# Pacing of deferred elementwise work inside the projection units, and the output projection's use of it

A Trainium2 kernel in Tile, reviewed for correctness before it was run.

## The reference

~~~python
import jax, jax.numpy as jnp
from jax import lax
import numpy as np
D_MODEL = 1024
BATCH = 1
SEQ = 512
DEPTH = 2
A_HEADS = 4
A_HEAD_DIM = 128
D_A = A_HEADS * A_HEAD_DIM
CHUNK = 128
B_GROUPS = 4
D_B = D_MODEL - D_A
B_CONV = 3
D_IN_AB = 2 * D_A + 3 * D_B
D_RNN = D_MODEL
LRU_HEADS = 8
LRU_HEAD_DIM = D_RNN // LRU_HEADS
C_CONV = 4
LRU_C = 8.0
N_GROUPS = 4
EXPERTS_PER_GROUP = 8
N_EXPERTS = N_GROUPS * EXPERTS_PER_GROUP
TOP_K = 2
D_EXPERT = 512
MOE_BLOCK = 128
N_EVEN = (DEPTH + 1) // 2
N_ODD = DEPTH // 2
EPS = 1e-6
kernel_name = "hybrid_gmlp_shortconv_rglru_hmoe"
def rms_norm(x, g):
    xf = x.astype(jnp.float32)
    y = xf * lax.rsqrt(jnp.mean(jnp.square(xf), axis=-1, keepdims=True) + EPS)
    return y.astype(x.dtype) * g
def layer_norm(x, g):
    xf = x.astype(jnp.float32)
    mu = jnp.mean(xf, axis=-1, keepdims=True)
    var = jnp.mean(jnp.square(xf - mu), axis=-1, keepdims=True)
    return ((xf - mu) * lax.rsqrt(var + EPS)).astype(x.dtype) * g
def causal_conv(x, w):
    k_width = w.shape[0]
    t_len = x.shape[1]
    xp = jnp.pad(x, ((0, 0), (k_width - 1, 0), (0, 0)))
    y = xp[:, 0:t_len] * w[0]
    for k in range(1, k_width):
        y = y + xp[:, k:k + t_len] * w[k]
    return y
def mixer_ab(h, w_in, a_ln_g, a_ws, a_ws_b, b_conv_w, w_out):
    bsz, t_len, _ = h.shape
    z = h @ w_in
    u, v, gate_b, gate_c, xb = jnp.split(
        z, [D_A, 2 * D_A, 2 * D_A + D_B, 2 * D_A + 2 * D_B], axis=-1)
    u = jax.nn.gelu(u)
    v = layer_norm(jax.nn.gelu(v), a_ln_g)
    vc = v.reshape(bsz, t_len // CHUNK, CHUNK, A_HEADS, A_HEAD_DIM)
    causal = jnp.tril(jnp.ones((CHUNK, CHUNK), dtype=bool))
    ws = jnp.where(causal, a_ws, 0.0)
    mixed = jnp.einsum('hts,bcshd->bcthd', ws, vc) + a_ws_b.T[:, :, None]
    y_a = u * mixed.reshape(bsz, t_len, D_A)
    y_b = gate_b * causal_conv(gate_c * xb, b_conv_w)
    return jnp.concatenate([y_a, y_b], axis=-1) @ w_out
def mixer_rglru(h, w_in, conv_w, conv_b, w_a, b_a, w_x, b_x, lam, w_out):
    bsz, t_len, _ = h.shape
    gate, xr = jnp.split(h @ w_in, [D_RNN], axis=-1)
    gate = jax.nn.gelu(gate)
    xr = causal_conv(xr, conv_w) + conv_b
    xh = xr.reshape(bsz, t_len, LRU_HEADS, LRU_HEAD_DIM)
    r = jax.nn.sigmoid(jnp.einsum('bthi,hij->bthj', xh, w_a).reshape(bsz, t_len, D_RNN) + b_a)
    i = jax.nn.sigmoid(jnp.einsum('bthi,hij->bthj', xh, w_x).reshape(bsz, t_len, D_RNN) + b_x)
    log_a = (LRU_C * r.astype(jnp.float32)) * jax.nn.log_sigmoid(lam.astype(jnp.float32))
    a = jnp.exp(log_a)
    b = jnp.sqrt(-jnp.expm1(2.0 * log_a)) * (i * xr).astype(jnp.float32)
    def combine(left, right):
        a_l, b_l = left
        a_r, b_r = right
        return a_l * a_r, a_r * b_l + b_r
    _, hseq = lax.associative_scan(combine, (a, b), axis=1)
    return (gate * hseq.astype(h.dtype)) @ w_out
def hierarchical_moe(h, w_rg, b_rg, w_re, b_re, w_gate, w_up, w_down):
    bsz, t_len, d = h.shape
    n_tok = bsz * t_len
    xt = h.reshape(n_tok, d)
    g_logits = (xt @ w_rg + b_rg).astype(jnp.float32)
    g_idx = jnp.argmax(g_logits, axis=-1)
    g_prob = jnp.take_along_axis(jax.nn.softmax(g_logits, axis=-1), g_idx[:, None], axis=-1)
    e_logits = (xt @ w_re + b_re).astype(jnp.float32).reshape(n_tok, N_GROUPS, EXPERTS_PER_GROUP)
    e_sel = jnp.take_along_axis(e_logits, g_idx[:, None, None], axis=1)[:, 0]
    top_val, top_idx = lax.top_k(e_sel, TOP_K)
    gates = g_prob * jax.nn.softmax(top_val, axis=-1)
    expert_ids = g_idx[:, None].astype(jnp.int32) * EXPERTS_PER_GROUP + top_idx.astype(jnp.int32)
    n_slots = n_tok * TOP_K
    n_blocks = -(-n_slots // MOE_BLOCK) + N_EXPERTS
    flat_e = expert_ids.reshape(n_slots)
    flat_tok = jnp.repeat(jnp.arange(n_tok, dtype=jnp.int32), TOP_K)
    flat_g = gates.reshape(n_slots)
    order = jnp.argsort(flat_e)
    sorted_e = flat_e[order]
    counts = jnp.bincount(flat_e, length=N_EXPERTS)
    starts = jnp.cumsum(counts) - counts
    padded = (counts + MOE_BLOCK - 1) // MOE_BLOCK * MOE_BLOCK
    pad_ends = jnp.cumsum(padded)
    pad_starts = pad_ends - padded
    dest = pad_starts[sorted_e] + (jnp.arange(n_slots, dtype=jnp.int32) - starts[sorted_e])
    slot_tok = jnp.full((n_blocks * MOE_BLOCK,), n_tok, jnp.int32).at[dest].set(flat_tok[order])
    slot_g = jnp.zeros((n_blocks * MOE_BLOCK,), jnp.float32).at[dest].set(flat_g[order])
    block_e = jnp.minimum(
        jnp.searchsorted(pad_ends, jnp.arange(n_blocks, dtype=jnp.int32) * MOE_BLOCK, side='right'),
        N_EXPERTS - 1)
    x_pad = jnp.concatenate([xt, jnp.zeros((1, d), xt.dtype)], axis=0)
    def expert_block(args):
        tok_b, g_b, e = args
        xb = x_pad[tok_b]
        hid = jax.nn.silu(xb @ w_gate[e]) * (xb @ w_up[e])
        return (hid @ w_down[e]) * g_b[:, None].astype(xb.dtype)
    y = lax.map(expert_block, (slot_tok.reshape(n_blocks, MOE_BLOCK),
                               slot_g.reshape(n_blocks, MOE_BLOCK), block_e))
    out = jax.ops.segment_sum(y.reshape(-1, d), slot_tok, num_segments=n_tok + 1)[:n_tok]
    return out.reshape(bsz, t_len, d)
def setup_inputs(seed: int = 0) -> dict:
    key = jax.random.key(seed)
    ks = jax.random.split(key, 26)
    def nrm(k, shape, scale):
        return jax.random.normal(k, shape, jnp.float32) * scale
    a8 = jax.random.uniform(ks[17], (N_ODD, D_RNN), jnp.float32, 0.9, 0.999)
    a_base = a8 ** (1.0 / LRU_C)
    c_lambda = jnp.log(a_base) - jnp.log1p(-a_base)
    return {
        "x": nrm(ks[0], (BATCH, SEQ, D_MODEL), 1.0),
        "norm_mix_g": 1.0 + nrm(ks[1], (DEPTH, D_MODEL), 0.05),
        "norm_ffn_g": 1.0 + nrm(ks[2], (DEPTH, D_MODEL), 0.05),
        "norm_final_g": 1.0 + nrm(ks[3], (D_MODEL,), 0.05),
        "ab_w_in": nrm(ks[4], (N_EVEN, D_MODEL, D_IN_AB), D_MODEL ** -0.5),
        "a_ln_g": 1.0 + nrm(ks[5], (N_EVEN, D_A), 0.05),
        "a_ws": nrm(ks[6], (N_EVEN, A_HEADS, CHUNK, CHUNK), CHUNK ** -0.5),
        "a_ws_b": 1.0 + nrm(ks[7], (N_EVEN, A_HEADS, CHUNK), 0.1),
        "b_conv_w": nrm(ks[8], (N_EVEN, B_CONV, D_B), B_CONV ** -0.5),
        "ab_w_out": nrm(ks[9], (N_EVEN, D_A + D_B, D_MODEL), (D_A + D_B) ** -0.5),
        "c_w_in": nrm(ks[10], (N_ODD, D_MODEL, 2 * D_RNN), D_MODEL ** -0.5),
        "c_conv_w": nrm(ks[11], (N_ODD, C_CONV, D_RNN), C_CONV ** -0.5),
        "c_conv_b": nrm(ks[12], (N_ODD, D_RNN), 0.01),
        "c_w_a": nrm(ks[13], (N_ODD, LRU_HEADS, LRU_HEAD_DIM, LRU_HEAD_DIM), LRU_HEAD_DIM ** -0.5),
        "c_b_a": nrm(ks[14], (N_ODD, D_RNN), 0.01),
        "c_w_x": nrm(ks[15], (N_ODD, LRU_HEADS, LRU_HEAD_DIM, LRU_HEAD_DIM), LRU_HEAD_DIM ** -0.5),
        "c_b_x": nrm(ks[16], (N_ODD, D_RNN), 0.01),
        "c_lambda": c_lambda,
        "c_w_out": nrm(ks[18], (N_ODD, D_RNN, D_MODEL), D_RNN ** -0.5),
        "moe_w_rg": nrm(ks[19], (DEPTH, D_MODEL, N_GROUPS), D_MODEL ** -0.5),
        "moe_b_rg": nrm(ks[20], (DEPTH, N_GROUPS), 0.01),
        "moe_w_re": nrm(ks[21], (DEPTH, D_MODEL, N_EXPERTS), D_MODEL ** -0.5),
        "moe_b_re": nrm(ks[22], (DEPTH, N_EXPERTS), 0.01),
        "moe_w_gate": nrm(ks[23], (DEPTH, N_EXPERTS, D_MODEL, D_EXPERT), D_MODEL ** -0.5),
        "moe_w_up": nrm(ks[24], (DEPTH, N_EXPERTS, D_MODEL, D_EXPERT), D_MODEL ** -0.5),
        "moe_w_down": nrm(ks[25], (DEPTH, N_EXPERTS, D_EXPERT, D_MODEL), D_EXPERT ** -0.5),
    }
def reference(x, norm_mix_g, norm_ffn_g, norm_final_g,
              ab_w_in, a_ln_g, a_ws, a_ws_b, b_conv_w, ab_w_out,
              c_w_in, c_conv_w, c_conv_b, c_w_a, c_b_a, c_w_x, c_b_x, c_lambda, c_w_out,
              moe_w_rg, moe_b_rg, moe_w_re, moe_b_re, moe_w_gate, moe_w_up, moe_w_down):
    for layer in range(DEPTH):
        idx = layer // 2
        h = rms_norm(x, norm_mix_g[layer])
        if layer % 2 == 0:
            x = x + mixer_ab(h, ab_w_in[idx], a_ln_g[idx], a_ws[idx], a_ws_b[idx],
                             b_conv_w[idx], ab_w_out[idx])
        else:
            x = x + mixer_rglru(h, c_w_in[idx], c_conv_w[idx], c_conv_b[idx], c_w_a[idx],
                                c_b_a[idx], c_w_x[idx], c_b_x[idx], c_lambda[idx], c_w_out[idx])
        h = rms_norm(x, norm_ffn_g[layer])
        x = x + hierarchical_moe(h, moe_w_rg[layer], moe_b_rg[layer], moe_w_re[layer],
                                 moe_b_re[layer], moe_w_gate[layer], moe_w_up[layer],
                                 moe_w_down[layer])
    return rms_norm(x, norm_final_g)
_drawn_inputs = setup_inputs
def setup_inputs(seed=0):
    import zlib
    import numpy as np
    out = dict(_drawn_inputs(seed))
    spreads = {}
    factors = {'c_b_a': 31.624, 'c_b_x': 8.0, 'moe_b_rg': 6.356, 'moe_b_re': 3.293}
    for name, (base, spread) in spreads.items():
        noise = np.random.default_rng([zlib.crc32(name.encode()), seed]).standard_normal(out[name].shape)
        drawn = base * np.exp(spread * noise) if base else spread * noise
        out[name] = __import__('jax').numpy.asarray(drawn.astype(out[name].dtype))
    for name, factor in factors.items():
        out[name] = (out[name] * factor).astype(out[name].dtype)
    return out
~~~

## The kernel before

This version read memory that it had not written, or went out of bounds:

~~~text
RuntimeError: Attempt to read data for sbuf tensor y_5926 (id: 838) accessed memory that's potentially conflicting with
  - w_4889 (line 91, id: 684)
~~~

Parts that the change does not touch are left out, as marked.

~~~python
from collections import deque
from contextlib import ExitStack
import concourse.bass as bass
import concourse.tile as tile
from concourse import mybir
from concourse._compat import with_exitstack
F32 = mybir.dt.float32
F32R = mybir.dt.float32r
BF = mybir.dt.bfloat16
I32 = mybir.dt.int32
AF = mybir.ActivationFunctionType
OP = mybir.AluOpType
AX = mybir.AxisListType
ENG = mybir.EngineType
P = 128
T = 512
NT = 4
D = 1024
NJ = 8
NE = 32
CAP = 64
NPAIR = NE // 2
NQ = NPAIR // 2
NOV = 16
NPT = NPAIR + NOV // 2
EPS = 1e-6
RING = 9
BIG = 1.0e6
@with_exitstack
def hybrid_trunk(ctx: ExitStack, tc: tile.TileContext, x, norm_mix_g, norm_ffn_g, norm_final_g,
# ... lines 31 to 35 left out
    V, A, G, TE, SY = nc.vector, nc.scalar, nc.gpsimd, nc.tensor, nc.sync
    cons = ctx.enter_context(tc.tile_pool(name="cons", bufs=1))
    ringp = ctx.enter_context(tc.tile_pool(name="ring", bufs=RING))
    big = ctx.enter_context(tc.tile_pool(name="big", bufs=1))
    ps = ctx.enter_context(tc.tile_pool(name="ps", bufs=1, space=bass.MemoryType.PSUM))
    ctx.enter_context(tc.manual_schedule())
    def bank(i, name, shape=(P, 512), dtype=F32):
        return ps.tile(list(shape), dtype, tag=f"b{i}", name=name)
    def f(ap):
        return ap.bitcast(F32)
    stream = []
    def units(kind, u, src, slot="w"):
        n = src.shape[1] * src.shape[2] // 2048
        k = src.shape[1] // n
        for i in range(n):
            stream.append((kind, u, src[:, i * k:(i + 1) * k, :], slot))
    def moe_stream(l):
        n = 0
        for i in range(NPAIR):
            for w, k in ((moe_w_gate, NJ), (moe_w_up, NJ), (moe_w_down, 4)):
                for s in range(2):
                    for e in (2 * i, 2 * i + 1):
                        r = n % (RING + 2) - RING
                        n += 1
                        units("moe", e, w[l, e].rearrange("(p j) f -> p j f", j=k)[:, s * k // 2:(s + 1) * k // 2, :],
                              "w" if r < 0 else f"D{r}")
    Y0 = (4, 5, 6, 7, 0, 1, 2, 3)
    Y1 = tuple(range(NJ))
    w_in3 = ab_w_in[0].rearrange("(p j) f -> p j f", j=NJ)
    w_o3 = ab_w_out[0].rearrange("(j p) f -> p j f", p=P)
# ... lines 66 to 83 left out
    def prefetch():
        while pos[0] < len(stream) and free[stream[pos[0]][3]]:
            _, _, src, slot = stream[pos[0]]
            pos[0] += 1
            free[slot] -= 1
            pool = ringp if slot == "w" else big
            if isinstance(src, list):
                t = pool.tile([P, len(src), src[0].shape[1], src[0].shape[2]], F32, tag=slot, name="w")
                for i, part in enumerate(src):
                    SY.dma_start(t[:, i], part)
            else:
                t = pool.tile([P, src.shape[1], src.shape[2]], F32, tag=slot, name="w")
                SY.dma_start(t, src)
            if slot == "C1":
                aside.append(t)
            else:
                ring.append((t, slot))
    def take(kind, u):
        while stream[pos[1]][3] == "C1":
            pos[1] += 1
        k, v, _, _ = stream[pos[1]]
        assert (k, v) == (kind, u), (k, v, kind, u)
        pos[1] += 1
        t, slot = ring.popleft()
# ... lines 108 to 115 left out
    def later(fn, cost=0.6, must=True):
        bg.append((fn, cost, must))
    def pump(budget):
        while bg and budget > 0:
            fn, cost, _ = bg.popleft()
            fn()
            budget -= cost
    def flush():
        while any(must for _, _, must in bg):
            bg.popleft()[0]()
    def buf(k, shape, name, dtype=F32):
        return big.tile([P, *shape], dtype, tag=f"q{k}", name=name)
    xres = big.tile([P, NT, D], F32, tag="xres", name="xres")
    x_t = x[0].rearrange("(c p) d -> p c d", p=P)
    gain0 = big.tile([P, D], F32, tag="gain", name="gain")
# ... lines 131 to 134 left out
    rows = cons.tile([P, P], F32, name="rows")
# ... lines 136 to 147 left out
    ji = big.tile([P, P], I32, tag="t21", name="ji")
    G.iota(ji, pattern=[[1, P]], base=0, channel_multiplier=-1)
    iota = cons.tile([P, 512], F32, name="iota")
    G.iota(iota, pattern=[[1, 512]], base=0, channel_multiplier=0, allow_small_or_imprecise_dtypes=True)
    pidx = cons.tile([P, NPT], F32, name="pidx")
    G.iota(pidx, pattern=[[P, NPT]], base=0, channel_multiplier=1, allow_small_or_imprecise_dtypes=True)
    prow = cons.tile([P, NPT + 1], F32, name="prow")
    G.iota(prow, pattern=[[P, NPT + 1]], base=0, channel_multiplier=0, allow_small_or_imprecise_dtypes=True)
    ident = cons.tile([P, P], F32, name="ident")
    V.tensor_scalar(ident, ji, 0.0, None, op0=OP.is_equal)
    dummy = cons.tile([P, 2], F32, name="dummy")
# ... lines 159 to 162 left out
    gcol = cons.tile([P, 2, NJ], F32, name="gcol")
# ... lines 164 to 173 left out
    ws = big.tile([P, NT, P], F32, tag="t20", name="ws")
    wr = cons.tile([P, 2, NJ, 36], F32, name="wr")
    upper = cons.tile([P, P], BF, name="upper")
    ones = cons.tile([P, P], BF, name="ones")
    e64 = cons.tile([P, NE], BF, name="e64")
    lim = cons.tile([P, NE], F32, name="lim")
    tri = cons.tile([P, 8, 8], F32, name="tri")
    cols = cons.tile([P, P], F32, name="cols")
    bw = big.tile([P, NT, P], F32, tag="sm1", name="bw")
    wst = big.tile([P, NT, P], F32, tag="sm2", name="wst")
    lc = cons.tile([P, 2, 8], F32, name="lc")
    half = cons.tile([P, 16], F32, name="half")
# ... lines 186 to 190 left out
        G.tensor_tensor(wr, wr, gcol.unsqueeze(3).to_broadcast([P, 2, NJ, 36]), op=OP.mult)
        V.tensor_scalar(upper, ji, 0.0, None, op0=OP.is_gt)
        V.memset(ones, 1.0)
        V.tensor_scalar(e64, iota[:, 0:NE], float(CAP), ident[:, 0:1], op0=OP.mult, op1=OP.mult)
        V.tensor_scalar(lim, iota[:, 0:NE], float(CAP), float(CAP), op0=OP.mult, op1=OP.add)
        V.tensor_tensor(tri, iota[:, None, 0:8].to_broadcast([P, 8, 8]),
                        iota[:, 0:8].unsqueeze(2).to_broadcast([P, 8, 8]), op=OP.is_lt)
    def columns():
        pt = bank(0, "pcols", (P, P))
        TE.transpose(pt, rows, ident)
        V.tensor_copy(cols, pt)
        pt = bank(1, "pbw")
        for h in range(NT):
            TE.matmul(pt[:, h * P:(h + 1) * P], ident[:, 120 + h:121 + h].to_broadcast([P, P]), rows,
                      start=True, stop=True)
        A.copy(bw, pt)
        pt = bank(2, "pws")
        for h in range(NT):
            TE.transpose(pt[:, h * P:(h + 1) * P], ws[:, h, :], ident)
        A.copy(wst, pt)
    def lambda_constants():
        lam = cols[:, 72:80]
        q = big.tile([P, 6, 8], F32, tag="lam", name="q")
        ab, ex, w, w2, acc, lo = (q[:, k] for k in range(6))
        V.tensor_scalar(ab, lam, -1.0, None, op0=OP.mult)
        V.tensor_tensor(ab, ab, lam, op=OP.min)
        A.activation(ex, ab, AF.Exp)
        V.tensor_scalar(w, ex, 2.0, None, op0=OP.add)
        V.reciprocal(w, w)
        V.tensor_tensor(w, w, ex, op=OP.mult)
        V.tensor_tensor(w2, w, w, op=OP.mult)
        V.memset(acc, 1.0 / 17)
        for k in (15, 13, 11, 9, 7, 5, 3, 1):
            V.tensor_tensor(acc, acc, w2, op=OP.mult)
            V.tensor_scalar(acc, acc, 1.0 / k, None, op0=OP.add)
        V.tensor_tensor(acc, acc, w, op=OP.mult)
        V.tensor_scalar(lo, lam, 0.0, -2.0, op0=OP.min, op1=OP.mult)
        V.scalar_tensor_tensor(lc[:, 0], acc, 4.0, lo, op0=OP.mult, op1=OP.add)
        V.tensor_scalar(lc[:, 1], lc[:, 0], -2.0, None, op0=OP.mult)
        V.tensor_scalar(half, cols[:, 56:72], 0.5, None, op0=OP.mult)
    def gain_row(r, b0):
        g = big.tile([P, D], F32, tag="gain", name="gain")
        for s in range(2):
            pg = bank(b0 + s, f"pg{s}")
            for i in range(4):
                TE.matmul(pg[:, i * P:(i + 1) * P],
                          ident[:, r + 4 * s + i:r + 4 * s + i + 1].to_broadcast([P, P]), rows,
                          start=True, stop=True)
            (A.copy if s else V.tensor_copy)(g[:, s * 512:(s + 1) * 512], pg)
        return g
    def rsqrt(ms):
        A.activation(ms[:, 1], ms[:, 0], AF.Sqrt)
        y, t = ms[:, 2], ms[:, 1]
        V.reciprocal(y, ms[:, 1])
        V.tensor_tensor(t, y, y, op=OP.mult)
        V.tensor_tensor(t, t, ms[:, 0], op=OP.mult)
        V.tensor_scalar(t, t, -0.5, 1.5, op0=OP.mult, op1=OP.add)
        V.tensor_tensor(y, y, t, op=OP.mult)
        return y
    class Norm:
        def __init__(self, gain, engines=(G,)):
            self.gain = gain
            self.engines = engines
            self.ss = big.tile([P, NT], F32, tag="ss", name="ss")
            self.hn = {}
            self.rstd = {}
        def scale(self, c):
            x3 = xres[:, c, :].rearrange("t (p j) -> t p j", j=NJ)
            g3 = self.gain.rearrange("t (p j) -> t p j", j=NJ)
            self.hn[c] = []
            for s in range(2):
                h = buf(2 * c + s, (4, P), "hn")
                self.hn[c].append(h)
                js = slice(4 * s, 4 * s + 4)
                self.engines[c % len(self.engines)].tensor_tensor(h.rearrange("t j p -> t p j"), x3[:, :, js], g3[:, :, js],
                                                                  op=OP.mult)
            junk = big.tile([P, D], F32, tag="junk", name="junk")
            A.activation(junk, xres[:, c, :], AF.Square, accum_out=self.ss[:, c:c + 1])
        def root(self, c, n=1):
            ms = big.tile([P, 3, n], F32, tag="ms", name="ms", bufs=4)
            V.tensor_scalar(ms[:, 0], self.ss[:, c:c + n], 1.0 / D, EPS, op0=OP.mult, op1=OP.add)
            r = rsqrt(ms)
            for i in range(n):
                self.rstd[c + i] = r[:, i:i + 1]
        def finish(self, c):
            for h in self.hn[c]:
                V.tensor_scalar(h, h, self.rstd[c], None, op0=OP.mult)
        def transposed(self, c, b0):
            out = []
            for s in range(2):
                pt = bank(b0 + s, f"ptr{s}", (P, 4, P))
                for i in range(4):
                    TE.transpose(pt[:, i, :], self.hn[c][s][:, i, :], ident)
                out.append(pt)
            return out
    def transposed_split(gain, b0, l):
        n = Norm(gain, (G, V) if l else (G,))
        hh = big.tile([P, NJ, T], F32R, tag="A", name="hh")
        hl = big.tile([P, NJ, T], F32R, tag="B", name="hl")
        def evac(c):
            for s, pt in enumerate(n.transposed(c, b0 + 2 * (c % 2))):
                dst = (slice(None), slice(4 * s, 4 * s + 4), slice(c * P, (c + 1) * P))
                A.copy(hh[dst], pt)
                V.tensor_tensor(hl[dst], pt, f(hh)[dst], op=OP.subtract)
        for step in range(NT + 2):
            if step < NT:
                n.scale(step)
            if 0 <= step - 1 < NT:
                n.root(step - 1)
                n.finish(step - 1)
            if 0 <= step - 2 < NT:
                evac(step - 2)
        return hh, hl
    par = [0]
    def split(w):
        par[0] += 1
        wh = big.tile([P, 512], F32R, tag=f"w{par[0] % 2}", name="wh")
        wl = big.tile([P, 512], F32R, tag=f"w{par[0] % 2 + 2}", name="wl")
        A.copy(wh, w)
        V.tensor_tensor(wl, w, f(wh), op=OP.subtract)
        return wh, wl
    def three(o, ah, al, bh, bl, first, last):
        TE.matmul(o, ah, bh, start=first, stop=False)
        TE.matmul(o, ah, bl, start=False, stop=False)
        TE.matmul(o, al, bh, start=False, stop=last)
    def unit(kind, u, b0, step, js=Y1, budget=1.9):
        o = [bank(b0 + m, f"pu{m}") for m in range(4)]
        w = take(kind, u)
        nxt = split(w[:, js[0] % 4, :])
        for n, j in enumerate(js):
            wh, wl = nxt
            if n + 1 < NJ:
                if n % 4 == 3:
                    w = take(kind, u)
                nxt = split(w[:, js[n + 1] % 4, :])
            if n % 4 == 3:
                done()
            for m in range(4):
                step(o[m], wh, wl, m, j, n == 0, n == NJ - 1)
            pump(budget)
        flush()
        return o
    def columns_of(hh, hl):
        def step(o, wh, wl, m, j, first, last):
            s = slice(m * P, (m + 1) * P)
            three(o, wh[:, s], wl[:, s], hh[:, j, :], hl[:, j, :], first, last)
        return step
    def rows_of(hh, hl):
        def step(o, wh, wl, c, j, first, last):
            s = slice(c * P, (c + 1) * P)
            three(o, hh(j)[:, s], hl(j)[:, s], wh, wl, first, last)
        return step
    class Y:
        def __init__(self):
            self.parts = {}
        def part(self, tag, j):
            k = f"{tag}{j // 4}"
            if k not in self.parts:
                self.parts[k] = big.tile([P, 4, T], F32R, tag=k, name="y")
            return self.parts[k][:, j % 4, :]
        def hi(self, j):
            return self.part("C", j)
        def lo(self, j):
            return self.part("D", j)
        def put(self, j, y):
            A.copy(self.hi(j), y)
            V.tensor_tensor(self.lo(j), y, f(self.hi(j)), op=OP.subtract)
    def mixer0():
        gain = gain0
        hh, hl = transposed_split(gain, 4, 0)
        late_constants()
        y = Y()
        step = columns_of(hh, hl)
        gc = [buf(m, (T,), "gc") for m in range(4)]
        z = [buf(4 + m, (T + 2,), "z") for m in range(4)]
        for m in range(4):
            V.memset(z[m][:, 0:2], 0.0)
        o = unit("wi0", 3, 0, step)
        for m in range(4):
            later(lambda m=m, o=o: A.copy(gc[m], o[m]), 0.3)
        later(columns, 0.6)
        later(lambda: warm(AF.Gelu_apprx_tanh), 0.1)
        o = unit("wi0", 4, 4, step)
        def conv(m, k):
            if k == 0:
                V.tensor_scalar(gc[m], z[m][:, 0:T], cols[:, m:m + 1], None, op0=OP.mult)
            else:
                V.scalar_tensor_tensor(gc[m], z[m][:, k:k + T], cols[:, 4 * k + m:4 * k + m + 1], gc[m],
                                       op0=OP.mult, op1=OP.add)
        for m in range(4):
            later(lambda m=m, o=o: V.tensor_tensor(z[m][:, 2:], o[m], gc[m], op=OP.mult))
        for m in range(4):
            for k in range(3):
                later(lambda m=m, k=k: conv(m, k))
        o = unit("wi0", 1, 0, rows_of(lambda j: hh[:, j, :], lambda j: hl[:, j, :]))
        vn = [buf(4 + c, (T,), "vn") for c in range(NT)]
        st = big.tile([P, NT, 6], F32, tag="st", name="st")
        mv = big.tile([P, NT, 2], F32, tag="mv", name="mv")
        ms = big.tile([P, 3, NT], F32, tag="ms0", name="ms")
        def vstat(c, o=o):
            A.activation(vn[c], o[c], AF.Gelu_apprx_tanh)
            V.bn_stats(st[:, c, :], vn[c])
            V.bn_aggr(mv[:, c, :], st[:, c, :])
        def vnorm():
            V.tensor_scalar(ms[:, 0], mv[:, :, 1], 1.0, EPS, op0=OP.mult, op1=OP.add)
            r = rsqrt(ms)
            for c in range(NT):
                V.tensor_scalar(vn[c], vn[c], mv[:, c, 0:1], r[:, c:c + 1], op0=OP.subtract, op1=OP.mult)
            warm(AF.Gelu_apprx_tanh)
        for c in range(NT):
            later(lambda c=c: vstat(c), 0.7)
        later(vnorm, 1.9)
        o = unit("wi0", 2, 4, step)
        mx = [bank(m, f"mx{m}") for m in range(4)]
        for m in range(4):
            V.tensor_tensor(gc[m], o[m], gc[m], op=OP.mult)
            for c in range(NT):
                TE.matmul(mx[m][:, c * P:(c + 1) * P], vn[c][:, m * P:(m + 1) * P], wst[:, m, :],
                          start=True, stop=True)
        mixed = [buf(4 + m, (T,), "mixed") for m in range(4)]
        def mix(m):
            V.scalar_tensor_tensor(mixed[m].rearrange("p (c t) -> p c t", c=NT),
                                   mx[m].rearrange("p (c t) -> p c t", c=NT), cols[:, 12 + m:13 + m],
                                   bw[:, m:m + 1, :].to_broadcast([P, NT, P]), op0=OP.mult, op1=OP.add)
        for m in range(4):
            later(lambda m=m: mix(m))
        for m in range(4):
            later(lambda m=m: y.put(4 + m, gc[m]))
        o = unit("wi0", 0, 4, step)
        def gated(m, o=o):
            ug = big.tile([P, T], F32, tag=f"t2{m % 2}", name="ug")
            A.activation(ug, o[m], AF.Gelu_apprx_tanh)
            V.tensor_tensor(mixed[m], mixed[m], ug, op=OP.mult)
            y.put(m, mixed[m])
        for m in range(4):
            later(lambda m=m: gated(m), 1.2)
        return y
    def mixer1():
        gain = gain_row(88, 0)
        hh, hl = transposed_split(gain, 4, 1)
        y = Y()
        step = columns_of(hh, hl)
        hs = {}
        wax = []
        xcs = [big.tile([P, 2, T], F32, tag="junk", name="xc"), big.tile([P, 2, T], F32, tag="gain", name="xc")]
        def recurrence(h0, o):
            hp = (h0, h0 + 1)
            xc = {h: xcs[(h0 // 2) % 2][:, h - h0, :] for h in hp}
            tr, ti, tt = {}, {}, {}
            def conv(h):
                m = h % 4
                A.activation(xc[h], o[m], AF.Identity, scale=cols[:, 40 + h:41 + h], bias=cols[:, 48 + h:49 + h])
                for k in (2, 1, 0):
                    d = 3 - k
                    V.scalar_tensor_tensor(xc[h][:, d:], o[m][:, :T - d], cols[:, 16 + 8 * k + h:17 + 8 * k + h],
                                           xc[h][:, d:], op0=OP.mult, op1=OP.add)
            def gates(h):
                if not wax:
                    wax.append(aside.popleft())
                for g, th in enumerate((tr, ti)):
                    pg = bank(h % 4, f"pgate{g}")
                    TE.matmul(pg, wax[0][:, g, h, :], xc[h], start=True, stop=True)
                    th[h] = buf(4 + 2 * (h % 2) + g, (T,), "th")
                    A.activation(th[h], pg, AF.Tanh, scale=0.5, bias=half[:, 8 * g + h:8 * g + h + 1])
            def decay(h):
                tt[h] = big.tile([P, T], F32, tag=f"t2{h % 2}", name="tt")
                A.activation(tt[h], tr[h], AF.Tanh, scale=lc[:, 0, h:h + 1], bias=lc[:, 0, h:h + 1])
                A.activation(tr[h], tr[h], AF.Exp, scale=lc[:, 1, h:h + 1], bias=lc[:, 1, h:h + 1])
                q = tr[h]
                V.tensor_scalar(q, q, 0.5, 0.5, op0=OP.mult, op1=OP.add)
                V.scalar_tensor_tensor(ti[h], ti[h], 1.0, xc[h], op0=OP.add, op1=OP.mult)
                V.scalar_tensor_tensor(xc[h], tt[h], 1.0, q, op0=OP.add, op1=OP.mult)
                V.scalar_tensor_tensor(q, xc[h], 2.0, q, op0=OP.subtract, op1=OP.mult)
                V.tensor_tensor(ti[h], ti[h], q, op=OP.mult)
                V.tensor_scalar(q, q, -2.0, -1.0, op0=OP.mult, op1=OP.add)
            def roots():
                for h in hp:
                    A.activation(tt[h], tt[h], AF.Sqrt)
                warm(AF.Exp)
            def scan(h):
                V.scalar_tensor_tensor(ti[h], ti[h], -1.0, tt[h], op0=OP.mult, op1=OP.mult)
                hs[h] = buf(h % 4, (T,), "hs")
                V.tensor_tensor_scan(hs[h], tr[h], ti[h], 0.0, op0=OP.mult, op1=OP.add)
            a, b = hp
            return [lambda: conv(a), lambda: conv(b), lambda: gates(a), lambda: gates(b),
                    lambda: decay(a), lambda: decay(b), roots, lambda: scan(a), lambda: scan(b)]
        def gated(h, o):
            ug = big.tile([P, T], F32, tag=f"t2{h % 2}", name="ug")
            A.activation(ug, o[h % 4], AF.Gelu_apprx_tanh)
            V.tensor_tensor(ug, ug, hs[h], op=OP.mult)
            y.put(h, ug)
        for s in range(2):
            o = unit("wi1", 2 + s, 0, step)
            first, second = recurrence(4 * s, o), recurrence(4 * s + 2, o)
            later(lambda: warm(AF.Exp), 0.1)
            for must, tasks in ((True, first[:2] + second[:2] + first[2:] + second[2:4]),
                                (False, second[4:] + [lambda: warm(AF.Gelu_apprx_tanh)])):
                for t in tasks:
                    later(t, 1.9, must)
            o = unit("wi1", s, 4, step)
            for m in range(4):
                later(lambda m=m, o=o, s=s: gated(4 * s + m, o), 1.2)
        return y
    def project(kind, y, js):
        wh = big.tile([P, NJ, T], F32R, tag="A", name="wh1")
        wl = big.tile([P, NJ, T], F32R, tag="B", name="wl1")
        held = [None]
        def early(n):
            if n % 4 == 0:
                held[0] = take(kind, 1)
            j = js[n]
            w = held[0][:, j % 4, :]
            A.copy(wh[:, j, :], w)
            V.tensor_tensor(wl[:, j, :], w, f(wh)[:, j, :], op=OP.subtract)
            if n % 4 == 3:
                done()
        o = unit(kind, 0, 0, rows_of(y.hi, y.lo), js)
        def add(c, o, u):
            s = slice(u * 512, (u + 1) * 512)
            V.tensor_tensor(xres[:, c, s], o, xres[:, c, s], op=OP.add)
        for n in range(NJ):
            early(n)
        for c in range(NT):
            add(c, o[c], 0)
        def part(c, ns):
            if 0 in ns:
                po[c] = bank(4 + c, f"po{c}")
            s = slice(c * P, (c + 1) * P)
            for n in ns:
                three(po[c], y.hi(js[n])[:, s], y.lo(js[n])[:, s], wh[:, js[n], :], wl[:, js[n], :], n == 0, n == NJ - 1)
            if NJ - 1 in ns:
                add(c, po[c], 1)
        po = {}
        return part
    class Moe:
        def __init__(self, l, b0):
            self.l = l
            self.norm = Norm(gain_row(96 + 8 * l, b0), (G,))
            s1 = big.tile([P, 512], F32, tag="sm1", name="s1")
            s2 = big.tile([P, 512], F32, tag="sm2", name="s2")
            self.rt = [big.tile([P, 512], F32, tag=f"t2{k}", name="rt") for k in range(2)]
            self.used = [0, 0]
            self.e12 = s1[:, 0:256].rearrange("p (k c e) -> p k c e", k=2, c=NT)
            self.over = s1[:, 256:384].rearrange("p (c e) -> p c e", c=NT)
            self.w = s1[:, 384:512].rearrange("p (c e) -> p c e", c=NT)
            self.s2 = s2
            self.eb = big.tile([P, NT, NE], BF, tag="eb", name="eb")
            self.lg = self.sm(NT, 36)
            self.slot = self.sm(2, NT)
            self.ht = {}
            self.brow = self.sm(36)
            pb = bank(b0 + 2, "pbrow", (P, 36))
            TE.matmul(pb, ident[:, 124 + l:125 + l].to_broadcast([P, P]), rows[:, 0:36], start=True, stop=True)
            V.tensor_copy(self.brow, pb)
            self.st = {}
            self.xt = {}
            self.pr = None
        def sm(self, *shape):
            n = 1
            for d in shape:
                n *= d
            k = 0 if self.used[0] + n <= 512 else 1
            t = self.rt[k][:, self.used[k]:self.used[k] + n]
            self.used[k] += n
            assert self.used[k] <= 512
            if len(shape) == 1:
                return t
            names = "abcd"[:len(shape)]
            return t.rearrange(f"p ({' '.join(names)}) -> p {' '.join(names)}",
                               **{k: d for k, d in zip(names, shape)})
        def squares(self, c):
            self.norm.scale(c)
        def root(self, c):
            self.norm.root(c)
        def turn(self, c):
            self.ht[c] = []
            for s in range(2):
                pt = bank(s, f"ptr{s}", (P, 4, P))
                xj = xres[:, c, :].rearrange("t (p j) -> t j p", j=NJ)
                for i in range(4):
                    TE.transpose(pt[:, i, :], xj[:, 4 * s + i, :], ident)
                h = big.tile([P, 4, P], F32, tag=f"w{2 * (c % 2) + s}", name="ht")
                (V.tensor_copy if s and c == NT - 1 else A.copy)(h, pt)
                self.ht[c].append(h)
        def logits(self, c):
            pl = bank(2, "plog", (P, 36))
            for j in range(NJ):
                TE.matmul(pl, self.ht[c][j // 4][:, j % 4, :], wr[:, self.l, j, :], start=(j == 0), stop=(j == NJ - 1))
            V.scalar_tensor_tensor(self.lg[:, c, :], pl, self.norm.rstd[c], self.brow, op0=OP.mult, op1=OP.add)
        def choose(self, c):
            def places(v, n, name):
                mine = v.unsqueeze(2).to_broadcast([P, n, n])
                other = v[:, None, :].to_broadcast([P, n, n])
                gt = big.tile([P, n, n], F32, tag="t1a", name="gt")
                eq = big.tile([P, n, n], F32, tag="t1b", name="eq")
                V.tensor_tensor(eq, other, mine, op=OP.is_equal)
                V.tensor_tensor(gt, other, mine, op=OP.is_gt)
                V.tensor_tensor(eq, eq, tri[:, 0:n, 0:n], op=OP.mult)
                V.tensor_tensor(gt, gt, eq, op=OP.add)
                r = self.sm(n)
                V.tensor_reduce(r, gt, op=OP.add, axis=AX.X)
                return r
            og, es = self.sm(4), self.sm(8)
            V.tensor_scalar(og, places(self.lg[:, c, 32:36], 4, "g"), 0.0, None, op0=OP.is_equal)
            ogb = og.unsqueeze(2).to_broadcast([P, 4, 8])
            pick = big.tile([P, 4, 8], F32, tag="t1a", name="pick")
            V.tensor_tensor(pick, self.lg[:, c, 0:32].rearrange("p (g e) -> p g e", g=4), ogb, op=OP.mult)
            V.tensor_reduce(es, pick.rearrange("p g e -> p e g"), op=OP.add, axis=AX.X)
            r = places(es, 8, "e")[:, None, :].to_broadcast([P, 4, 8])
            V.scalar_tensor_tensor(self.eb[:, c].rearrange("p (g e) -> p g e", g=4), r, 1.0, ogb,
                                   op0=OP.is_le, op1=OP.mult)
            for k in range(2):
                V.scalar_tensor_tensor(self.e12[:, k, c].rearrange("p (g e) -> p g e", g=4), r, float(k), ogb,
                                       op0=OP.is_equal, op1=OP.mult)
        def slots(self, c):
            if self.pr is None:
                self.pr = bank(3, "prank", (P, NT + 1, NE))
            pr = self.pr[:, c, :]
            TE.matmul(pr, ones, e64, start=True, stop=False)
            for cc in range(c):
                TE.matmul(pr, ones, self.eb[:, cc, :], start=False, stop=False)
            TE.matmul(pr, upper, self.eb[:, c, :], start=False, stop=True)
            V.tensor_tensor(self.over[:, c], pr, lim, op=OP.is_ge)
            V.scalar_tensor_tensor(self.w[:, c], self.over[:, c], BIG, pr, op0=OP.mult, op1=OP.add)
            pk = big.tile([P, 2, NE], F32, tag="t1a", name="pk")
            V.tensor_tensor(pk, self.e12[:, :, c], self.w[:, c:c + 1].to_broadcast([P, 2, NE]), op=OP.mult)
            V.tensor_reduce(self.slot[:, :, c], pk, op=OP.add, axis=AX.X)
        def spread(self, q, c):
            if c == 0:
                self.st[q] = []
                self.sq = self.slot
                if q:
                    self.sq = big.tile([P, 2, NT], F32, tag="sq", name="sq", bufs=2)
                    V.tensor_scalar(self.sq, self.slot, -256.0 * q, None, op0=OP.add)
            if c % 2 == 0:
                self.st[q].append(buf(2 * (q % 2) + c // 2, (2, 256), "st", F32R))
            tmp = big.tile([P, 256], F32, tag="t1a", name="tmp")
            V.tensor_scalar(tmp, iota[:, 0:256], self.sq[:, 0, c:c + 1], None, op0=OP.is_equal)
            V.scalar_tensor_tensor(self.st[q][c // 2][:, c % 2], iota[:, 0:256], self.sq[:, 1, c:c + 1], tmp,
                                   op0=OP.is_equal, op1=OP.add)
        def parts(self, c):
            if c == 0:
                self.xh = big.tile([P, NT, NJ, P], F32R, tag="A", name="xh")
                self.xl = big.tile([P, NT, NJ, P], F32R, tag="B", name="xl")
            r = self.norm.rstd[c]
            for s, h in enumerate(self.norm.hn[c]):
                js = slice(4 * s, 4 * s + 4)
                A.activation(self.xh[:, c, js], h, AF.Copy, scale=r)
                V.scalar_tensor_tensor(self.xl[:, c, js], h, r, f(self.xh)[:, c, js], op0=OP.mult, op1=OP.subtract)
        def gather(self, q, j, n=256, st=None):
            if j == 0:
                self.xt[q] = big.tile([P, NJ, n], F32, tag=f"C{q % 2}" if q < NQ else "junk", name="xt")
            st = st or (lambda c: self.st[q][c // 2][:, c % 2])
            px = bank((5, 2)[j % 2] if q == 0 else 5, "px", (P, n))
            for c in range(NT):
                TE.matmul(px, self.xh[:, c, j, :], st(c), start=(c == 0), stop=False)
                TE.matmul(px, self.xl[:, c, j, :], st(c), start=False, stop=(c == NT - 1))
            (A.copy if j % 2 or q == 0 else V.tensor_copy)(self.xt[q][:, j, :], px)
        def gates(self):
            sm, pr, l3 = self.sm, self.pr, self.lg[:, :, 32:36]
# ... lines 651 to 697 left out
            po = big.tile([P, 2 * NT, P], F32, tag="junk", name="po")
# ... lines 699 to 701 left out
            self.obf = big.tile([P, NOV], F32, tag="obf", name="obf")
            le_b = big.tile([P, NOV, 16], F32, tag="t1b", name="le_b")
# ... lines 704 to 713 left out
            self.cnt_i = big.tile([1, 1], I32, tag="cnt_i", name="cnt_i")
            V.tensor_copy(self.cnt_i, nit[0:1, 0:1])
        def by_slot(self):
            self.sr = big.tile([P, 2, T], F32, tag="gain", name="sr")
# ... lines 718 to 725 left out
            self.gs = big.tile([P, NPT], F32, tag="gs", name="gs")
            A.copy(self.gs, pgs)
        def place(self, col):
            sp = big.tile([P, T], F32R, tag="w0", name="sp")
            tmp = big.tile([P, T], F32, tag="t1b", name="tmp")
# ... lines 731 to 733 left out
        def combine(self, col, yh, yl):
            sp = []
            def step(c, s):
                if not sp:
                    sp.append(self.place(col))
# ... lines 739 to 742 left out
                V.tensor_tensor(xres[:, c, d], pc, xres[:, c, d], op=OP.add)
            return [lambda c=c, s=s: step(c, s) for c in range(NT) for s in range(2)]
        def two(self, o, xt, w, j, first, last, wide):
            for s in range(2):
                TE.matmul(o[64 * s:64 * s + 64, :], xt[:, 64 * s:64 * s + 64], w[s][:, j, wide],
                          start=first, stop=last)
        def experts(self, xt, gate_col, weights, done, between, during=lambda k, j: None, n=4):
            pg, pu = bank(0, "pg"), bank(1, "pu")
            for k, o in enumerate((pg, pu)):
# ... lines 752 to 758 left out
                if k == 0:
                    sg = big.tile([P, 512], F32, tag="w1", name="sg")
                    A.activation(sg, pg, AF.Silu)
            hid = big.tile([P, 512], F32, tag="w2", name="hid")
# ... lines 763 to 767 left out
            hT = big.tile([P, 4, P], F32, tag="w3", name="hT")
# ... lines 769 to 829 left out
        def overflow(self, n_over):
            slot = big.tile([P, 2, NT], F32, tag="sq", name="slot", bufs=2)
            go = big.tile([P, NOV // 2], F32, tag="go", name="go")
            col = big.tile([P, 1], F32, tag="ocol", name="col")
# ... lines 834 to 836 left out
            nxt = big.tile([P, NOV], F32, tag="nxt", name="nxt")
            eid = big.tile([1, 2], I32, tag="eid", name="eid")
            with tc.For_i(0, n_over, 1):
# ... lines 840 to 844 left out
                for c in range(NT):
                    tmp = big.tile([P, P], F32, tag="t1a", name="tmp")
# ... lines 847 to 851 left out
                def loaded(k, part):
                    src, n = ((moe_w_gate, NJ), (moe_w_up, NJ), (moe_w_down, 4))[k]
                    wo = big.tile([P, 2, n // 4, 4096 // n], F32, tag="C0", name="wo")
# ... lines 855 to 863 left out
                for t in (self.obf, go):
# ... lines 865 to 867 left out
                    V.tensor_copy(t[:, 0:n - w], nxt[:, 0:n - w])
    def moe_after(kind, y, js, l, stop_here):
        part = project(kind, y, js)
        whole = range(NJ)
        if stop_here:
# ... lines 873 to 931 left out
    y = mixer1()
    moe_after("wo1", y, Y1, 1, stop == "m1")
    if stop == "m1":
        return
# ... lines 936 to 942 left out
    for c in range(NT):
        r = big.tile([P, D], F32, tag="A", name="r")
# ... lines 945 to 947 left out
_INS = ['x', 'norm_mix_g', 'norm_ffn_g', 'norm_final_g',
# ... lines 949 to 951 left out
_OUTS = [((1, 512, 1024), 'float32')]
def kernel(**inputs):
# ... lines 954 to 960 left out
    for name in _INS:
        a = _np.ascontiguousarray(inputs[name])
        arrays[f"in_{name}_dram"] = a
        args.append(nc.dram_tensor(f"in_{name}_dram", a.shape, _mybir.dt.from_np(a.dtype), kind="ExternalInput").ap())
    for i, (shape, dtype) in enumerate(_OUTS):
        dt = _mybir.dt.from_np(_np.dtype(dtype))
        args.append(nc.dram_tensor(f"out_{i}_dram", shape, dt, kind="ExternalOutput").ap())
# ... lines 968 to 973 left out
~~~

## The change

The kernel queues elementwise work with `later` and drains it between matmul groups in `unit`, so that ScalarE and VectorE run under the tensor engine. The change gives `unit` a parameter `by`: from that contraction step on, the whole queue is drained instead of one budget's worth. The output projection asks for a budget of 2.4 and `by` equal to 4, so that the mixer's last four output blocks are written before the second half of the contraction reads them. Other units keep the default, which empties the queue at their last step.

~~~diff
--- before.py
+++ after.py
@@ -312,9 +312,9 @@
     def three(o, ah, al, bh, bl, first, last):
         TE.matmul(o, ah, bh, start=first, stop=False)
         TE.matmul(o, ah, bl, start=False, stop=False)
         TE.matmul(o, al, bh, start=False, stop=last)
-    def unit(kind, u, b0, step, js=Y1, budget=1.9):
+    def unit(kind, u, b0, step, js=Y1, budget=1.9, by=NJ):
         o = [bank(b0 + m, f"pu{m}") for m in range(4)]
         w = take(kind, u)
         nxt = split(w[:, js[0] % 4, :])
         for n, j in enumerate(js):
@@ -326,9 +326,9 @@
             if n % 4 == 3:
                 done()
             for m in range(4):
                 step(o[m], wh, wl, m, j, n == 0, n == NJ - 1)
-            pump(budget)
+            pump(budget if n + 1 < by else 1e9)
         flush()
         return o
     def columns_of(hh, hl):
         def step(o, wh, wl, m, j, first, last):
@@ -503,9 +503,9 @@
             A.copy(wh[:, j, :], w)
             V.tensor_tensor(wl[:, j, :], w, f(wh)[:, j, :], op=OP.subtract)
             if n % 4 == 3:
                 done()
-        o = unit(kind, 0, 0, rows_of(y.hi, y.lo), js)
+        o = unit(kind, 0, 0, rows_of(y.hi, y.lo), js, 2.4, 4)
         def add(c, o, u):
             s = slice(u * 512, (u + 1) * 512)
             V.tensor_tensor(xres[:, c, s], o, xres[:, c, s], op=OP.add)
         for n in range(NJ):
~~~

## The check

The check is the build for the chip, then a run in the instruction-level simulator with its race detector on. The run must end, and the outputs must be finite and agree with the reference within bounds. The ways it can end:

A. it passes
B. a data race: two accesses to the same memory (SBUF, PSUM or DRAM) that nothing orders, a PSUM bank conflict among them
C. a semaphore race: a wait that different increments can meet, or an increment or clear that is not ordered with a wait and can change what the wait sees
D. deadlock or hang: instructions wait on each other for ever, whether the build finds the cycle, the simulator stops, or the run times out
E. NaN or inf turns up in an output or on the way
F. wrong values: finite, but they differ from the reference by more than the check allows
G. a read of memory that was never written or still holds another tile's data, or an access out of bounds
H. the build refuses the kernel: no space, an operand or instruction that the hardware rules do not allow, or a check of the builder such as low-precision accumulation
I. the chip stops the program with an error

## The review, before the run

**The old fault.** Counting from `def prefetch()` at line 84, line 91 is the list-source branch of `prefetch`. That is the combined gate-weight tile `wax`, indexed `wax[0][:, g, h, :]` and kept in slot C1. The conflicting `y` tile is therefore `y.hi(4..7)`, tag C1, in `mixer1`.

Old trace for s=1:
- The queue holds one warm (0.1), 13 must tasks and 6 optional ones, all twenty but the warm costing 1.9.
- `unit("wi1", 1, 4, step)` pumps eight times at 1.9, which runs the warm and 8 tasks. `flush` runs the other 5 must tasks.
- Six optional tasks stay queued ahead of the four `gated` calls.
- In the output projection the pumps after n=0..5 each run one optional task. `gated(4)` is emitted only after n=6.
- With `js=Y1`, step n=4 already reads `y.hi(4)`, so it reads bytes that still belong to `wax`.

**New trace, mixer1.** The default is `by=NJ`, and `n + 1 < by` is false at n=7. So `pump(1e9)` empties the queue at the end of every ordinary unit, optional tasks included. The projection then starts with only `gated(4..7)` at 1.2 each. A budget of 2.4 runs two per pump, so all four are emitted after n=1. Even with the six optional tasks still queued, the pumps at n=0..2 would run two each and the full drain at n=3 would run all four `gated`. Either way `y.put(4..7)` precedes the reads at n=4 in program order, and Tile then orders PE behind ACT and DVE.

**New trace, mixer0.** `js=Y0` reads 4..7 first. Those are put during `unit("wi0", 0, 4, step)` and flushed there. `gated(0..3)` run after n=0 and n=1, and block 0 is first read at n=4. Safe.

**Does the earlier drain break anything?** The n=7 drain sits where `flush` already sat and keeps FIFO order. Every queued closure depends only on work traced before it.
- **PSUM banks 0–3:** the visible optional tasks (`decay`, `roots`, `scan`, warm) show no PSUM operand. `conv` and `gates`, which do use these banks, are must tasks and finish before the projection takes them.
- **PSUM banks 4–7:** `gated` reads them while the projection writes 0–3. `po` takes 4–7 only in `part`, after the unit returns.
- **C1:** the last `wax` read is `gates(7)`, a must task, before `gated(4)` first writes the tile. Both tiles are 8 KiB per partition.
- **q0–q3:** `hs[4..7]` reuse these, but `gated(0..3)` ran inside `unit("wi1", 3, 0, step)` before any scan of s=1.
- **q4–q7 (`th`):** the second pair's gates come after the first pair's scans. Safe.
- **t20/t21:** `tt` is last read in `scan`, and `ug` is written later. Safe.
- **junk and gain (`xcs`):** last read in `decay`, now drained before the projection; the MoE takes these tags afterwards.
- **w0–w3 splits:** at n=3 the split for n=4 is traced before the pump. It needs only the matmuls of n=2 to finish, so there is no cycle with `gated`.

**Semaphores and numerics.** Tile generates the waits and the change adds no manual one. The arithmetic is the same; only its position moves.

**Least trusted place.** The hidden slot accounting (`free`, `done`, `moe_after`) for D0/D1 in layer 1. The `early` calls free the ring before `part` reads `y.lo`, so an ungated D0 prefetch would be traced while `y.lo` still needs that slot. Layer 0 takes the same path and the old run got past it, and the change does not alter that accounting. Code after the old failure point has not been shown running in layer 1, so some risk remains.

Chances: A 0.82, B 0.03, C 0.01, D 0.03, E 0.01, F 0.04, G 0.04, H 0.01, I 0.01.
Forecast: A.

## The result

The version passed the check.

## Why

The old run decides where the danger lay. Its message names a `y` tile read over bytes of a `w` tile made at line 91. Counting from `def prefetch()` at line 84, that line is the list-source branch, whose four-dimensional tile fits `wax[0][:, g, h, :]`. That tile is kept in slot C1, and `y.hi(4)` to `y.hi(7)` live in a tile tagged C1.

**Producer before reader.** In `unit`, the `step` calls of trip n are traced before the pump of trip n. With `js=Y1`, block 4 is first read at n=4, so `gated(4)` must be traced by the pump of n=3. Before the change six optional tasks of cost 1.9 stood ahead of the `gated` calls. One ran per pump, and `gated(4)` came after n=6.

After the change, `pump(budget if n + 1 < by else 1e9)` with the default `by=NJ` empties the queue at n=7 of every unit, optional tasks included. The projection then begins with four tasks of cost 1.2. The call `unit(kind, 0, 0, rows_of(y.hi, y.lo), js, 2.4, 4)` traces two after n=0 and two after n=1. Once the writes precede the reads in code order, Tile's tracking makes the matmuls wait for the writes.

**Two protections.** By count, either half would have sufficed alone (not run). With only the default drain and the old budget, the four `gated` calls still go two per pump. With the six tasks still queued, a budget of 2.4 clears two per pump at n=0 to 2, and `by=4` empties the rest at n=3.

The value 4 is the last one whose full drain precedes the n=4 read whatever the queue holds. With 5, the drain would come after that read, and the budgeted pumps of n=0 to 3 would have to cover it. Passing `Y0` with `wo1` would read block 4 at n=0, before any pump of that unit, and by the same count repeat the old fault (not run). After `mixer0`, whose call of `moe_after` is not shown, `Y0` is the order that fits, because there the pending blocks are 0 to 3.

**Reuse of C1.** The last reader of `wax` is `gates(7)`. It sits in the must list through `second[2:4]`, so it is traced before any `gated` of the second half is queued.

**Reuse of other slots.** `hs` for heads 4 to 7 takes q0 to q3 again. `gated(0)` to `gated(3)` are queued before it and run inside `unit("wi1", 3, 0, step)`. The `xcs` tiles, tagged junk and gain, are last used in `decay`, which the drain now places before the projection.

**PSUM.** `conv` and `gates` use banks 0 to 3 and are must tasks, traced before the projection takes those banks. `gated` reads banks 4 to 7, which `part` takes only after `unit` returns.

The evidence does not settle which half of the change did the work, since neither was run alone. The accounting in `free` and `done` for the D slots is not visible. The pass shows only that it held in this run.

## On a chip

The pass leaves open whether the routing choices and final values stay within bounds with the chip's own Gelu, Tanh, Exp, Sqrt and Silu. The Trainium skill's page "ScalarE: Activation LUTs" describes these as piecewise cubic table fits that are not exact in fp32, and nothing shown says how closely the simulator follows them. Whether the fuller drains cost time on a chip rests on nothing shown.

## The review in hindsight

The review was right, and the deciding step was the queue count. It listed one warm, 13 must tasks and 6 optional tasks, followed them through eight pumps and `flush`, and found `gated(4)` traced after n=6 while block 4 is read at n=4. This explained the old message and gave the exact deadline that the change had to meet.

It then counted the new pumps against that deadline with only the four `gated` tasks queued and with the six tasks left over, so the conclusion did not rest on one half of the change. It also followed the earlier drain through the tags and banks that the moved tasks touch, and gave a reason for each.

The place it trusted least, the slot accounting for D0 and D1 in layer 1, gave no trouble in the run. It was a fair reservation, since that bookkeeping lies largely in lines not visible.

## What to carry to other kernels

When deferred work is traced from a queue with budgets, count the tasks ahead of each producer and find the trip at which it is traced. Then compare that with the trip of the first read, remembering whether the drain comes before or after the reads in a trip. A dependency tracker can order a read only after a write that precedes it in code order; a read traced first can meet bytes of the slot's earlier owner, as in the old run. When a drain is moved earlier, check every tag and bank that the moved tasks use against the owner of each before them, whose last reads are best still traced first, and against the next owner.
